# A change to a kernel

A Trainium2 kernel in Tile. Each change is traced through the code before it is run; then its result is given, and at the end why.

## The inputs

From the reference program:

~~~python
D_MODEL = 1024
BATCH = 1
SEQ = 512
DEPTH = 2
DN_HEADS = 8
DN_HEAD_DIM = 128
DN_WIDTH = DN_HEADS * DN_HEAD_DIM
DN_CONV = 4
DN_CHUNK = 64
DA_HEADS = 12
DA_HEAD_DIM = 64
DA_WIDTH = DA_HEADS * DA_HEAD_DIM
DA_PATTERNS = ((128, 1), (512, 4), (2048, 16))
DA_BLOCK = 128
ALIBI_MAX_EXP = 8.0
D_FF = 2816
MACARON_WEIGHT = 0.5
NORM_EPS = 1e-6
N_ADA = 9
IN_SPLITS = (3 * DN_WIDTH, DN_WIDTH, DN_HEADS, DN_HEADS,
             DA_WIDTH, DA_WIDTH, DA_WIDTH, D_MODEL, D_MODEL)
IN_COLS = 3 * DN_WIDTH + DN_WIDTH + 2 * DN_HEADS + 3 * DA_WIDTH + 2 * D_MODEL
kernel_name = "hybrid_deltanet_dilated_attn_macaron_adaln"
_drawn_inputs = setup_inputs
def setup_inputs(seed: int = 0) -> dict:
    key = jax.random.key(seed)
    ks = jax.random.split(key, 24)
    f32 = jnp.float32
    D = D_MODEL
    def nrm(k, shape, scale):
        return jax.random.normal(k, shape, f32) * scale
    x = nrm(ks[0], (BATCH, SEQ, D), 1.0)
    c = nrm(ks[1], (BATCH, D), 1.0)
    ada_w = nrm(ks[2], (DEPTH, D, N_ADA * D), 0.5 * D ** -0.5)
    ada_b = nrm(ks[3], (DEPTH, N_ADA * D), 0.02)
    ln_ffn1 = 1.0 + nrm(ks[4], (DEPTH, D), 0.02)
    ln_mix = 1.0 + nrm(ks[5], (DEPTH, D), 0.02)
    ln_ffn2 = 1.0 + nrm(ks[6], (DEPTH, D), 0.02)
    ffn1_wg = nrm(ks[7], (DEPTH, D, D_FF), D ** -0.5)
    ffn1_wu = nrm(ks[8], (DEPTH, D, D_FF), D ** -0.5)
    ffn1_wd = nrm(ks[9], (DEPTH, D_FF, D), D_FF ** -0.5)
    w_in = nrm(ks[10], (DEPTH, D, IN_COLS), D ** -0.5)
    conv_w = nrm(ks[11], (DEPTH, DN_CONV, 3 * DN_WIDTH), DN_CONV ** -0.5)
    a_log = jnp.log(jax.random.uniform(ks[12], (DEPTH, DN_HEADS), f32, 1.0, 16.0))
    dt = jnp.exp(jax.random.uniform(ks[13], (DEPTH, DN_HEADS), f32,
                                    math.log(1e-3), math.log(1e-1)))
    dt_bias = dt + jnp.log(-jnp.expm1(-dt))
    dn_norm = 1.0 + nrm(ks[14], (DEPTH, DN_HEAD_DIM), 0.02)
    w_a = nrm(ks[15], (DEPTH, DN_WIDTH, D), DN_WIDTH ** -0.5)
    w_b = nrm(ks[16], (DEPTH, DA_WIDTH, D), DA_WIDTH ** -0.5)
    w_o = nrm(ks[17], (DEPTH, D, D), D ** -0.5)
    ffn2_wg = nrm(ks[18], (DEPTH, D, D_FF), D ** -0.5)
    ffn2_wu = nrm(ks[19], (DEPTH, D, D_FF), D ** -0.5)
    ffn2_wd = nrm(ks[20], (DEPTH, D_FF, D), D_FF ** -0.5)
    final_norm = 1.0 + nrm(ks[21], (D,), 0.02)
    return {"x": x, "c": c, "ada_w": ada_w, "ada_b": ada_b,
            "ln_ffn1": ln_ffn1, "ln_mix": ln_mix, "ln_ffn2": ln_ffn2,
            "ffn1_wg": ffn1_wg, "ffn1_wu": ffn1_wu, "ffn1_wd": ffn1_wd,
            "w_in": w_in, "conv_w": conv_w, "a_log": a_log, "dt_bias": dt_bias,
            "dn_norm": dn_norm, "w_a": w_a, "w_b": w_b, "w_o": w_o,
            "ffn2_wg": ffn2_wg, "ffn2_wu": ffn2_wu, "ffn2_wd": ffn2_wd,
            "final_norm": final_norm}
def setup_inputs(seed=0):
    import zlib
    import numpy as np
    out = dict(_drawn_inputs(seed))
    spreads = {}
    factors = {'ln_ffn1': 8.0, 'ln_mix': 8.0, 'ln_ffn2': 8.0, 'dn_norm': 8.0, 'final_norm': 2.75}
    for name, (base, spread) in spreads.items():
        noise = np.random.default_rng([zlib.crc32(name.encode()), seed]).standard_normal(out[name].shape)
        drawn = base * np.exp(spread * noise) if base else spread * noise
        out[name] = __import__('jax').numpy.asarray(drawn.astype(out[name].dtype))
    for name, factor in factors.items():
        out[name] = (out[name] * factor).astype(out[name].dtype)
    return out
~~~

## The kernel

This version passes the check below. Parts that the changes do not touch are left out, as marked.

~~~python
import math
from contextlib import ExitStack
import concourse.bass as bass
import concourse.tile as tile
from concourse import mybir
from concourse._compat import with_exitstack
F32 = mybir.dt.float32
F32R = mybir.dt.float32r
I32 = mybir.dt.int32
AF = mybir.ActivationFunctionType
OP = mybir.AluOpType
AX = mybir.AxisListType
PSUM = bass.MemoryType.PSUM
DRAM = bass.MemoryType.DRAM
L = 2
D = 1024
S = 512
NF = 8
FF = 22
NT = 4
DH = 8
EPS = 1e-6
JOIN = (2, 1, 1, 1, 1, 1, 1, 0)
TAIL = 4
LAT, MARGIN = 150, 200
SUMS, SPREAD = 24, 54
NBIG = 84
AHEAD = 1.75
CHUNKS = ((0, 6), (6, 12), (12, 16), (16, 22))
T_BA = -1
T_DA = 32
T_GA = 50
T_GB = 58
MIX = ([("head", i) for i in range(4)] + [("pair", 0), ("pair", 1), ("head", 4), ("pair", 2), ("head", 5),
                                          ("pair", 3), ("head", 6), ("pair", 4), ("head", 7), ("pair", 5)])
def ffn_order(first):
    seq = [("gu", i) for i in range(first)]
    nxt = first
    for ci, (lo, hi) in enumerate(CHUNKS):
        while nxt < min(hi + 1, FF):
            seq.append(("pair", nxt))
            nxt += 2
        seq.append(("down", ci))
    return seq
def first_gu(l, f):
    return 6 if (l, f) == (0, 0) else 4
@with_exitstack
def trunk(ctx: ExitStack, tc: tile.TileContext, x, c, ada_w, ada_b, ln, w_gu, w_dn, w_in, w_ba, conv_w,
# ... lines 49 to 51 left out
    const = ctx.enter_context(tc.tile_pool(name="const", bufs=1))
    wp = ctx.enter_context(tc.tile_pool(name="wp", bufs=1))
    bigp = ctx.enter_context(tc.tile_pool(name="bigp", bufs=NBIG))
    dnp = ctx.enter_context(tc.tile_pool(name="dnp", bufs=1))
    sp = ctx.enter_context(tc.tile_pool(name="sp", bufs=2))
    psp = ctx.enter_context(tc.tile_pool(name="psp", bufs=8, space=PSUM))
    drp = ctx.enter_context(tc.tile_pool(name="drp", bufs=2, space=DRAM))
    uid = [0]
    def nm(s):
        uid[0] += 1
        return f"{s}_{uid[0]}"
    def big(s, shape=(128, 512), dt=F32):
        return bigp.tile(list(shape), dt, name=nm(s), tag="big")
    def bank(s, shape=(128, 512)):
        return psp.tile(list(shape), F32, name=nm(s), tag="ps")
    def small(s, shape, dt=F32, bufs=2):
        return sp.tile(list(shape), dt, name=nm(s), tag=s, bufs=bufs)
    clock, ready = {"S": 0.0, "D": 0.0}, {}
    est = {"mark": 0.0}
    PRICE = {"V": (66, 1.042), "A": (93, 0.83), "P": (150, 2.1)}
    class Engine:
        def __init__(self, key, engine):
            self.key, self.engine = key, engine
            clock[key] = 0.0
# ... lines 76 to 99 left out
    V, A, P, T = (Engine(k_, e_) for k_, e_ in zip("VAPT", (nc.vector, nc.scalar, nc.gpsimd, nc.tensor)))
    def load(out, in_):
        clock["S"] = max(clock["S"], clock["T"], ready.get(in_.tensor.name, 0.0) + LAT) + 475
        clock["D"] = max(clock["D"], clock["S"] + 650) + 4 * math.prod(out.shape) / 360
        ready[out.tensor.name] = clock["D"] + 500
        est["mark"] = max(est["mark"], clock["D"] + 500)
        nc.sync.dma_start(out=out, in_=in_)
    cm = const.tile([128, 4, 128], F32, name="cm")
    triu, after, ident, onesm = (cm[:, i, :] for i in range(4))
    caT = [None, None]
    h = [big("h") for k in range(NF)]
    sel = const.tile([128, 16], F32, name="sel")
    after_r = const.tile([128, 128], F32R, name="after_r")
    lnt = const.tile([128, 3 * L, NF], F32, name="lnt")
    fin = const.tile([128, NF], F32, name="fin")
    adab = const.tile([128, L, 72], F32, name="adab")
    mod = const.tile([128, L, 72], F32, name="mod")
    acc2 = const.tile([128, L, 72, 2], F32, name="acc2")
    cw = const.tile([128, L, 24, 4], F32, name="cw")
    dnn = const.tile([128, L], F32, name="dnn")
    alog = const.tile([128, L, DH], F32, name="alog")
    dtb = const.tile([128, L, DH], F32, name="dtb")
# ... lines 122 to 124 left out
    def c_load():
        for i in range(2):
            caT[i] = big("ca")
            nc.sync.dma_start(out=caT[i], in_=bass.AP(tensor=c.tensor, offset=c.offset + 512 * i,
                                                      ap=[[0, 128], [1, 512]]))
    def c_silu():
        for i in range(2):
            t = big("ct")
            A.activation(out=t, in_=caT[i], func=AF.Tanh, scale=0.5)
            V.scalar_tensor_tensor(out=caT[i], in0=t, scalar=1.0, in1=caT[i], op0=OP.add, op1=OP.mult)
# ... lines 135 to 156 left out
    def run(lane, gen):
        lanes[lane].append([gen, 0.0])
    def tick():
        for n in lanes:
            step(n)
        ada_tick()
    def drain(*names):
        while any(lanes[n] for n in names):
            t = clock["T"]
            for n in lanes:
                step(n)
            if clock["T"] == t:
                clock["T"] += 100
# ... lines 170 to 208 left out
    st = {"load": 0, "split": 0, "use": 0, "ahead": 3, "lead": 0, "raw": 4}
    raws, splits, sums, pend = {}, {}, {}, []
    ADD_AGE = 3
    def w_load():
# ... lines 213 to 218 left out
        if narrow:
            raws[n] = wp.tile([128, nk, 32], F32, name=nm("wb"), tag="wb", bufs=1)
# ... lines 221 to 239 left out
    def w_add(age=0):
        while pend and pend[0][0] >= age:
            _, out, src = pend.pop(0)
            nc.gpsimd.dma_start(out=out, in_=src, accum_op=OP.add)
        for p in pend:
            p[0] += 1
    def weight(job):
        return 4 if job[1] is None else 1
    def halves(r):
        wh, wl = big("wh", (128, r.shape[1], 128), F32R), big("wl", (128, r.shape[1], 128), F32R)
        A.activation(out=wh, in_=r, func=AF.Copy)
        V.tensor_tensor(out=wl, in0=r, in1=wh.bitcast(F32), op=OP.subtract)
        return wh, wl
    def w_sums(n):
        while st["load"] <= n + 1:
            w_load()
        w_add()
        (a11, a12), (s1, a22) = (raws[i] for i in (n, n + 1))
        s2, s4 = (big(f"ws{i}", (128, 4, 128)) for i in (2, 4))
        P.tensor_tensor(out=s2, in0=s1, in1=a11, op=OP.add)
        P.tensor_tensor(out=s4, in0=a12, in1=s2, op=OP.add)
        sums[n] = [s1, s2, *sums[n], s4]
# ... lines 262 to 268 left out
        for n_, j_ in jobs[st["split"]:st["split"] + 4]:
# ... lines 270 to 292 left out
    def w_fill():
        while len(raws) < st["raw"] and st["load"] < len(units):
            w_load()
    def w_ahead(lead):
        while st["split"] < len(jobs) and st["lead"] < lead:
            w_split()
    def w_get(key, ahead=None, part=None):
        job = jobs[st["use"]]
        ahead = st["ahead"] if ahead is None else ahead
        assert units[job[0]][0] == key and job[1] == part, (units[job[0]][0], key, job, part)
        while st["split"] <= st["use"]:
            if ahead < 0:
                break
            w_split()
        st["use"] += 1
        st["lead"] -= weight(job)
        w_ahead(4 * ahead)
        return splits.pop(job)
    Q = 3
    def mm_list(lst, q=Q):
        for i, (ps, lhsT, rhs, start, stop) in enumerate(lst):
            T.matmul(ps, lhsT=lhsT, rhs=rhs, start=start, stop=stop, skip_group_check=q != Q)
            if i % q == q - 1:
                tick()
    def passes(w, xs, ks, sl=slice(0, S)):
        return ([(w[k][0], xs[k][0][:, sl]) for k in ks] + [(w[k][1], xs[k][0][:, sl]) for k in ks]
                + [(w[k][0], xs[k][1][:, sl]) for k in ks])
    def dense(key, xs):
        w = w_get(key)
        ps = bank("mm")
        lst = passes(w, xs, range(len(xs)))
        mm_list([(ps, a, b, i == 0, i == len(lst) - 1) for i, (a, b) in enumerate(lst)])
        return ps
    def dense_pair(keys, us, ts):
        X, Y, Z = bank("mX"), bank("mY"), bank("mZ")
# ... lines 328 to 330 left out
        def b(k0, sl):
            return [(us[k][0][:, sl], us[k][1][:, sl]) for k in range(k0, k0 + 4)]
        def copy(out, ps):
            A.activation(out=out, in_=ps[:, lo], func=AF.Copy)
        def add(out, ps):
            V.tensor_tensor(out=out, in0=ps[:, lo], in1=out, op=OP.add)
        def copy_add(out, ps):
            copy(c3, ps)
            V.tensor_tensor(out=out, in0=c3, in1=out, op=OP.add)
# ... lines 340 to 349 left out
        return c1, c2
    def dense_late(keys, xs):
        ws = [w_get(k_) for k_ in keys]
        pss = [bank("mm") for _ in keys]
        n = len(xs) - 1
        for w, ps in zip(ws, pss):
            lst = passes(w, xs, range(n))
            mm_list([(ps, a, b, i == 0, False) for i, (a, b) in enumerate(lst)])
        for w, ps in zip(ws, pss):
            lst = passes(w, xs, [n])
            mm_list([(ps, a, b, False, i == 2) for i, (a, b) in enumerate(lst)])
        return pss
# ... lines 362 to 374 left out
    NADA = 4
    def ada_load():
        n = ada["load"]
        if n < len(ada_seq):
            l, col, i = ada_seq[n]
            r = big("ad")
            load(out=r, in_=ada_w[l, col][:, 512 * i:512 * i + 512])
            ada_raw[n] = r
            ada["load"] += 1
    def ada_step(split=False):
        n = ada["pos"]
        while ada["load"] < min(n + (NADA if ada["rate"] > 0 else 1), ada["stop"]):
# ... lines 387 to 397 left out
    def ada_tick():
        if ada["rate"] <= 0 or ada["pos"] >= ada["stop"]:
            return
        ada["cnt"] += ada["rate"]
        while ada["cnt"] >= 1 and ada["pos"] < ada["stop"]:
            ada["cnt"] -= 1
            ada_step()
    def ada_need(l, g):
        sl = slice(8 * g, 8 * g + 8)
        last = max(i for i, (l_, c_, _) in enumerate(ada_seq) if l_ == l and sl.start <= c_ < sl.stop)
        while ada["pos"] <= last:
            ada_step()
        m = mod[:, l, sl]
        V.tensor_tensor(out=m, in0=acc2[:, l, sl, 0], in1=acc2[:, l, sl, 1], op=OP.add)
        V.tensor_tensor(out=m, in0=m, in1=adab[:, l, sl], op=OP.add)
        return m
# ... lines 414 to 424 left out
        for _ in range(iters):
# ... lines 426 to 437 left out
    def rsqrt_small(E, v, n, s):
        for y in rsqrt_ops(E, v, n, s):
            pass
        return y
    nacc = {}
    HALF = [slice(0, 256), slice(256, 512)]
    def norm_sq(k, sl=slice(0, S)):
        if k == 0:
            nacc["t"] = big("acc")
        sq = nacc["t"] if k == 0 else big("sq")
        A.activation(out=sq[:, sl], in_=h[k][:, sl], func=AF.Square)
        def add():
            if k:
                V.tensor_tensor(out=nacc["t"][:, sl], in0=nacc["t"][:, sl], in1=sq[:, sl], op=OP.add)
        return add
    def norm_acc(k, adds):
        adds.append(norm_sq(k))
        if len(adds) > 1:
            adds.pop(0)()
    class Norm:
        def __init__(self, t0, n):
            self.t0, self.n, self.acc = t0, n, nacc["t"]
        def sums(self):
            self.ps = bank("ns")
            self.b = self.ps[:, :128 * self.n] if self.n < NT else bank("nb")
            c0 = 128 * self.n if self.n < NT else 0
            for i in range(self.n):
                t = self.t0 + i
                T.matmul(self.ps[:, c0 + i:c0 + i + 1], lhsT=self.acc[:, 128 * t:128 * t + 128],
                         rhs=onesm[:, 0:1], start=True, stop=True)
            self.src = self.ps[:, c0:c0 + self.n]
        def newton(self):
            v = small("nv", [128, self.n])
            V.tensor_scalar(out=v, in0=self.src, scalar1=1.0 / D, scalar2=EPS, op0=OP.mult, op1=OP.add)
            yield
            it = rsqrt_ops(V, v, self.n, "nr")
            for y in it:
                self.r = y
                yield
        def spread(self):
            for i in range(self.n):
                T.matmul(self.b[:, 128 * i:128 * i + 128], lhsT=self.r[:, i:i + 1].to_broadcast([128, 128]),
                         rhs=ident, start=True, stop=True)
    def gains(l, i):
        sh, sc = ada_need(l, 3 * i), ada_need(l, 3 * i + 1)
        G = small("G", [128, NF], bufs=4)
        V.scalar_tensor_tensor(out=G, in0=sc, scalar=1.0, in1=lnt[:, 3 * l + i, :], op0=OP.add, op1=OP.mult)
        return G, sh
    def u_ops(k, u, sl, b, G, sh, y=None):
        n = sl.stop - sl.start
        y1, y = big("y1"), big("y")[:, :n] if y is None else y[:, sl]
        V.tensor_tensor(out=y1[:, :n], in0=h[k][:, sl], in1=b, op=OP.mult)
        A.activation(out=u[0][:, sl], in_=y1[:, :n], func=AF.Identity, scale=G, bias=sh)
        P.tensor_scalar(out=y, in0=y1[:, :n], scalar1=G, scalar2=sh, op0=OP.mult, op1=OP.add)
        def low():
            V.tensor_tensor(out=u[1][:, sl], in0=y, in1=u[0][:, sl].bitcast(F32), op=OP.subtract)
        return y, low
    def halves_sums(ys):
        lo, hi = HALF
        h12 = dnp.tile([128, 4, 2, 256], F32R, name=nm("th"), tag="MT")
        l12 = dnp.tile([128, 4, 2, 256], F32R, name=nm("tl"), tag="W")
        h34 = [dnp.tile([128, 2, 2, 256], F32R, name=nm("th"), tag=t_) for t_ in ("bt", "R")]
        ts = [[None] * 4 for _ in range(4)]
        l34 = [None] * 4
        def make(k0):
            for k in range(k0, 4, 2):
# ... lines 504 to 507 left out
                E = (P, V)[k0]
# ... lines 509 to 524 left out
    def pull(gen, n=1):
        for _ in range(n):
            next(gen, None)
    def tail(keys, xs, gt, nxt, Gs, adds):
        o0 = NF - len(keys)
        ws = [w_get(k_, ahead=len(keys) - 1 - i) for i, k_ in enumerate(keys)]
# ... lines 531 to 533 left out
        def mms(j, hf):
            lst = passes(ws[j], xs, range(nk), HALF[hf])
            return [(pss[j][:, HALF[hf]], a, b, i == 0, i == len(lst) - 1) for i, (a, b) in enumerate(lst)]
        def upd(j, hf):
            o, sl = o0 + j, HALF[hf]
            V.scalar_tensor_tensor(out=h[o][:, sl], in0=pss[j][:, sl], scalar=gt[:, o:o + 1], in1=h[o][:, sl],
                                   op0=OP.mult, op1=OP.add)
            return norm_sq(o, sl)
# ... lines 542 to 551 left out
        def to(pos):
            nonlocal at
            mm_list(rest[at:pos])
            at = pos
# ... lines 556 to 566 left out
        def scaled(E, k, hf):
            z = zs[4 * hf + k // 2][:, k % 2, :]
            if E is A:
                A.activation(out=z, in_=h[k][:, HALF[hf]], func=AF.Copy, scale=fin[:, k:k + 1])
            else:
                E.tensor_scalar(out=z, in0=h[k][:, HALF[hf]], scalar1=fin[:, k:k + 1], scalar2=None, op0=OP.mult)
        def result(k, b, hf):
            z = zs[4 * hf + k // 2]
            V.tensor_tensor(out=z, in0=z, in1=b[:, None, :].to_broadcast([128, 2, 256]), op=OP.mult)
            nc.sync.dma_start(out=out[k:k + 2, :, HALF[hf]].rearrange("k p s -> p k s"), in_=z)
# ... lines 577 to 604 left out
        us = [(big("uh", dt=F32R), big("ul", dt=F32R)) for _ in range(NF)]
        narrow = [k_[0] == "in" and k_[2] == T_BA for k_ in nxt[2]]
        ys = {}
        yt = [big("y") for _ in range(NF)] if not any(narrow) else [None] * NF
        def first(k, hf):
            for w, p, thin in zip(nws, pn, narrow):
                if thin:
                    for j in range(k - 3, k + 1) if k % 4 == 3 else ():
                        c = slice(32 * (j % 4), 32 * (j % 4) + 32)
                        T.matmul(p[c, HALF[hf]], lhsT=w[:, j, :], rhs=ys.pop(j),
                                 start=j < 4, stop=j >= 4)
                else:
                    for part in range(2):
                        T.matmul(p[:, HALF[hf]], lhsT=w[k][part], rhs=us[k][0][:, HALF[hf]],
                                 start=k == 0 and part == 0, stop=False)
        def late(hf):
            return [(p[:, HALF[hf]], w[k][0], us[k][1][:, HALF[hf]], False, k == NF - 1)
                    for w, p, thin in zip(nws, pn, narrow) if not thin for k in range(NF)]
        def uo(k, hf):
            ys[k], low = u_ops(k, us[k], HALF[hf], (n0, n1)[hf].b, G[:, k:k + 1], sh[:, k:k + 1], yt[k])
            return low
        g1 = n1.newton()
        low = None
        for k in range(NF):
            nlow = uo(k, 0)
            if k == 1:
                adds.append(upd(TAIL - 1, 1))
                adds.pop(0)()
            if k == 2:
                adds.pop(0)()
            if k >= 4:
                pull(g1)
# ... lines 637 to 663 left out
    def start(l, keys):
# ... lines 665 to 667 left out
        def loads(k):
            if k < NF:
                ada_load()
                ada_load()
                for _ in range(JOIN[k]):
                    w_load()
                ada_load()
                ada_load()
# ... lines 676 to 693 left out
        def y1():
            if len(y1s) < NF:
                t = big("y1")
                V.tensor_tensor(out=t, in0=h[len(y1s)], in1=nm_.b, op=OP.mult)
                y1s.append(t)
        def mm(j, q, part, x):
            T.matmul(pss[j], lhsT=ws[j][q][part], rhs=us[q][x], start=q == part == x == 0,
                     stop=q == NF - 1 and x == 1)
        def joining(k):
            for _ in range(JOIN[k]):
                w_split(load=False)
                ws.append(w_get(keys[len(ws)], ahead=-1))
        def scales(k):
            for _ in range(2):
                ada_step(split=True)
        scales(0)
        for k in range(NF):
# ... lines 711 to 750 left out
            for j in range(now):
                mm(j, k, 0, 1)
        A.activation(out=after_r, in_=after, func=AF.Copy)
        V.tensor_tensor(out=sel, in0=ident[:, 0:16], in1=ident[:, 32:48], op=OP.add)
        for g in (64, 96):
# ... lines 756 to 759 left out
    def split(y, s):
        hi, lo = big(s + "h", dt=F32R), big(s + "l", dt=F32R)
        A.activation(out=hi, in_=y, func=AF.Copy)
        V.tensor_tensor(out=lo, in0=y, in1=hi.bitcast(F32), op=OP.subtract)
        return hi, lo
    def ffn(l, f, us, pss, ts, nxt):
        act = {}
        st.update(ahead=AHEAD, raw=4)
        ada.update(rate=0.13, stop=min(len(ada_seq), 144 * l + 96 * f + 80))
        if (l, f) != (0, 0):
            ada["rate"] = 0.0
            c_load()
            def late():
                for _ in range(24):
                    yield False
                c_silu()
                ada["rate"] = 0.13
            run("post", late())
        seq = ffn_order(first_gu(l, f))
        def gate(cs, done):
            for c_, sign in zip(cs, (0.5, -0.5)):
                t = big("t")
                A.activation(out=t, in_=c_, func=AF.Tanh, scale=sign)
                yield
                V.scalar_tensor_tensor(out=c_, in0=t, scalar=1.0, in1=c_, op0=OP.add, op1=OP.mult)
                done.append(c_)
                yield
        def product(i, gs, done, ups):
            for j, (c_, y) in enumerate(zip(gs, ups)):
                while len(done) <= j:
                    yield False
                V.tensor_tensor(out=y, in0=c_, in1=y, op=OP.mult)
                yield
                act[i + j] = split(y, "a")
                yield
# ... lines 795 to 797 left out
        for (pg, _), t in zip(there, tanhs):
            A.activation(out=t, in_=pg, func=AF.Tanh, scale=0.5)
        for (pg, pu), t, y in zip(there, tanhs, ys):
            V.scalar_tensor_tensor(out=t, in0=t, scalar=1.0, in1=pg, op0=OP.add, op1=OP.mult)
            V.tensor_tensor(out=y, in0=t, in1=pu, op=OP.mult)
        for i, y in enumerate(ys):
            act[i] = split(y, "a")
        for kind, i in seq[len(there):]:
# ... lines 806 to 822 left out
            else:
# ... lines 824 to 828 left out
                lo, hi = CHUNKS[i]
                xs = [act.pop(j) for j in range(lo, hi)]
                last = i == len(CHUNKS) - 1
                st["ahead"] = 4 if last else AHEAD
                if last:
                    ada["rate"] = 0.0
# ... lines 835 to 837 left out
                while o < (NF - TAIL if last else NF):
                    if last and o:
                        st["ahead"] = 3 + o
                    if last and o == 0:
                        pd = dense_late([("dn", l, f, i, q) for q in range(3)], xs)
                    else:
                        pd = [dense(("dn", l, f, i, o), xs)]
                    for p in pd:
                        V.scalar_tensor_tensor(out=h[o], in0=p, scalar=gt[:, o:o + 1], in1=h[o],
# ... lines 847 to 849 left out
                        o += 1
        return tail([("dn", l, f, i, q) for q in range(NF - TAIL, NF)], xs, gt, nxt, Gs, adds)
    def mixer(l, us, pss, _, nxt):
        hd = {}
        sc = {}
        def g_chain(pba):
            ba = big("ba")
            A.activation(out=ba, in_=pba, func=AF.Copy)
            yield
            pt = bank("bat", [128, NT, 16])
            for t in range(NT):
                T.matmul(pt[:, t, :], lhsT=ba[:, 128 * t:128 * t + 128], rhs=sel, start=True, stop=True)
            yield
            eb = small("eb", [128, NT, DH])
            A.activation(out=eb, in_=pt[:, :, :DH], func=AF.Exp, scale=-1.0)
            xa = small("xa", [128, NT, DH])
            V.tensor_tensor(out=xa, in0=pt[:, :, DH:], in1=dtb[:, l:l + 1, :].to_broadcast([128, NT, DH]),
                            op=OP.add)
            na = small("na", [128, NT, DH])
            V.scalar_tensor_tensor(out=na, in0=xa, scalar=-1.0, in1=xa, op0=OP.mult, op1=OP.min)
            V.tensor_scalar(out=xa, in0=xa, scalar1=0.0, scalar2=None, op0=OP.max)
            ea = small("ea", [128, DH])
            A.activation(out=ea, in_=alog[:, l, :], func=AF.Exp)
            en = small("en", [128, NT, DH])
            A.activation(out=en, in_=na, func=AF.Exp)
            P.tensor_scalar(out=eb, in0=eb, scalar1=1.0, scalar2=None, op0=OP.add)
            P.tensor_scalar(out=ea, in0=ea, scalar1=-1.0, scalar2=None, op0=OP.mult)
            yield
            beta = small("beta", [128, NT, DH])
            V.reciprocal(out=beta, in_=eb)
            dn_ = small("dn_", [128, NT, DH])
            P.tensor_scalar(out=dn_, in0=en, scalar1=2.0, scalar2=None, op0=OP.add)
            yield
            V.reciprocal(out=dn_, in_=dn_)
            P.tensor_tensor(out=en, in0=en, in1=dn_, op=OP.mult)
            P.tensor_tensor(out=dn_, in0=en, in1=en, op=OP.mult)
            p = small("pl", [128, NT, DH])
            P.tensor_scalar(out=p, in0=dn_, scalar1=2.0 / 15, scalar2=2.0 / 13, op0=OP.mult, op1=OP.add)
            for n in (11, 9, 7, 5, 3, 1):
                P.tensor_tensor(out=p, in0=p, in1=dn_, op=OP.mult)
                P.tensor_scalar(out=p, in0=p, scalar1=2.0 / n, scalar2=None, op0=OP.add)
            P.tensor_tensor(out=p, in0=p, in1=en, op=OP.mult)
            P.tensor_tensor(out=p, in0=p, in1=xa, op=OP.add)
            g = small("g", [128, NT, DH])
            P.tensor_tensor(out=g, in0=p, in1=ea[:, None, :].to_broadcast([128, NT, DH]), op=OP.mult)
            yield
            pg = bank("gs", [128, 3, NT, DH])
            for i, m in enumerate((triu, after, onesm)):
                T.matmul(pg[:, i], lhsT=m, rhs=g, start=True, stop=True)
            yield
            ex = small("ex", [128, 3, NT, DH])
            A.activation(out=ex, in_=pg, func=AF.Exp)
            neg = small("neg", [128, NT, DH])
            V.tensor_scalar(out=neg, in0=ex[:, 0], scalar1=-1.0, scalar2=None, op0=OP.mult)
            gh, gl = small("gh", [128, NT, DH], F32R), small("gl", [128, NT, DH], F32R)
            A.activation(out=gh, in_=g, func=AF.Copy)
            P.tensor_tensor(out=gl, in0=g, in1=gh.bitcast(F32), op=OP.subtract)
            sc.update(beta=beta, g=(gh, gl), eg=ex[:, 0], ed=ex[:, 1], el=ex[:, 2], neg=neg)
        def qkv(kind, hh, ps):
            base = {"q": 0, "k": 8, "v": 16}[kind]
            w = cw[:, l, base + hh, :]
            y = big("cy")
            A.activation(out=y, in_=ps, func=AF.Copy, scale=w[:, 3:4])
            yield
            for j in range(1, 4):
# ... lines 915 to 928 left out
        def head_prep(hh, MT, i, ds_m):
            while ("v", hh) not in hd or "neg" not in sc or (hh >= 4 and "inv" not in hd):
                yield False
            kT, qT, vT, sqq = hd["k", hh], hd["q", hh], hd["v", hh], hd.pop(("sqq", hh))
            pk = bank("pk", [128, NT, 128])
            for t in range(NT):
# ... lines 935 to 941 left out
            A.activation(out=sqk, in_=pk, func=AF.Square)
            kt = big("kt", (128, NT, 128))
            A.activation(out=kt, in_=pk, func=AF.Copy)
            ss = small("ss", [128, 2 * NT])
            V.tensor_reduce(out=ss[:, :NT], in_=sqk, axis=AX.X, op=OP.add)
# ... lines 947 to 952 left out
            pd = bank("pd", [128, NT, 128])
            for i_, g in enumerate(gu):
                T.matmul(pd, lhsT=after_r, rhs=g, start=i_ == 0, stop=i_ == 1)
            P.tensor_scalar(out=ss, in0=ss, scalar1=4 * EPS, scalar2=None, op0=OP.add)
# ... lines 957 to 969 left out
            E = big("E", (128, NT, 128))
# ... lines 971 to 979 left out
            hd["vt", hh] = vt
            P.tensor_tensor(out=kt, in0=kt, in1=ced.unsqueeze(2).to_broadcast([128, NT, 128]), op=OP.mult)
            hd["kt", hh] = kt
            yield
            pm = bank("pm", [128, NT, 128])
# ... lines 985 to 1001 left out
        def inverse(MT, W, ds_m, second):
            while second and "scan" not in hd:
                yield False
            bt = dnp.tile([64, 32, 32], F32, name=nm("bt"), tag="bt")
            R = dnp.tile([64, 32, 32], F32, name=nm("R"), tag="R")
# ... lines 1007 to 1012 left out
            for j in range(31):
                n, m = 31 - j, j + 1
                tmp = dnp.tile([64, 256], F32, name=nm("tmp"), tag="tmp")
# ... lines 1016 to 1020 left out
            RT = dnp.tile([64, 32, 32], F32, name=nm("RT"), tag="bt")
# ... lines 1022 to 1024 left out
            for src in (R, RT):
                ds_ = drp.tile([4, 16, 32, 32], F32, name=nm("ds"), tag="ds2")
# ... lines 1027 to 1029 left out
            X = dnp.tile([128, 16, 64], F32, name=nm("X"), tag="R")
            P.memset(X, 0.0)
            yield
            for ds_, dst, wide in zip(dss, (X, W), (False, True)):
                for b in range(4):
                    c0 = 32 * b if wide else 32 * (b % 2)
# ... lines 1036 to 1044 left out
            Y = big("Y", (128, 16, 32))
            A.activation(out=Y[32:64], in_=py[32:64], func=AF.Copy)
            V.tensor_copy(out=Y[96:128], in_=py[96:128])
            yield
# ... lines 1049 to 1059 left out
            for s in (0, 64):
                A.activation(out=X[s + 32:s + 64, :, 0:32], in_=p1[s + 32:s + 64], func=AF.Copy, scale=-1.0)
                V.tensor_scalar(out=W[s:s + 32, :, s + 32:s + 64], in0=p2[s:s + 32], scalar1=-1.0,
                                scalar2=None, op0=OP.mult)
            yield
            Ys = []
            for q in range(2):
# ... lines 1067 to 1073 left out
                Y = big("Y2", (128, 8, 64))
                (A.activation(out=Y[64:128], in_=py[64:128], func=AF.Copy) if q == 0 else
                 V.tensor_copy(out=Y[64:128], in_=py[64:128]))
                Ys.append(Y)
            yield
            for q in range(2):
# ... lines 1080 to 1083 left out
                yield
                (A.activation(out=W[0:64, 8 * q:8 * q + 8, 64:128], in_=pw[0:64], func=AF.Copy, scale=-1.0)
                 if q == 0 else
                 V.tensor_scalar(out=W[0:64, 8 * q:8 * q + 8, 64:128], in0=pw[0:64], scalar1=-1.0,
                                 scalar2=None, op0=OP.mult))
            yield
        def scan(heads, W):
            st_ = None
            n = len(heads)
            for t in range(NT):
                tt = slice(128 * t, 128 * t + 128)
                if t:
                    p1 = bank("p1", [128, 4, 128])
                    for i, hh in enumerate(heads):
                        T.matmul(p1[:, i, :], lhsT=hd["k", hh][:, tt], rhs=st_[:, i, :], start=True, stop=True)
                    yield
                    R = big("R", (128, 4, 128))
                    for i, hh in enumerate(heads):
                        V.scalar_tensor_tensor(out=R[:, i, :], in0=p1[:, i, :], scalar=sc["neg"][:, t, hh:hh + 1],
                                               in1=hd["vt", hh][:, t, :], op0=OP.mult, op1=OP.add)
                    po = bank("po", [128, 4, 128])
                    for i, hh in enumerate(heads):
                        T.matmul(po[:, i, :], lhsT=hd["q", hh][:, tt], rhs=st_[:, i, :], start=True, stop=True)
                    yield
                pw = bank("pw", [128, 4, 128])
                for i, hh in enumerate(heads):
                    T.matmul(pw[:, i, :], lhsT=W[:, 4 * i + t, :],
                             rhs=R[:, i, :] if t else hd["vt", hh][:, t, :], start=True, stop=True)
                if t:
                    o = big("o", (128, 4, 128))
                    for i, hh in enumerate(heads):
                        A.activation(out=o[:, i, :], in_=po[:, i, :], func=AF.Copy,
                                     scale=sc["eg"][:, t, hh:hh + 1])
                yield
                w = big("w", (128, 4, 128))
                A.activation(out=w, in_=pw, func=AF.Copy)
                yield
                if t < NT - 1:
                    pst = bank("pst", [128, 4, 128])
                    for i, hh in enumerate(heads):
                        T.matmul(pst[:, i, :], lhsT=hd["kt", hh][:, t, :], rhs=w[:, i, :], start=True, stop=True)
                    yield
                    new = big("st", (128, 4, 128))
                    if t == 0:
                        A.activation(out=new, in_=pst, func=AF.Copy)
                    else:
                        for i, hh in enumerate(heads):
                            V.scalar_tensor_tensor(out=new[:, i, :], in0=st_[:, i, :],
                                                   scalar=sc["el"][:, t, hh:hh + 1], in1=pst[:, i, :],
                                                   op0=OP.mult, op1=OP.add)
                    st_ = new
                po2 = bank("po2", [128, 4, 128])
                for i, hh in enumerate(heads):
                    T.matmul(po2[:, i, :], lhsT=hd["qk", hh][:, t, :], rhs=w[:, i, :], start=True, stop=True)
                yield
                if t:
                    V.tensor_tensor(out=o, in0=o, in1=po2, op=OP.add)
                else:
                    o = big("o", (128, 4, 128))
                    A.activation(out=o, in_=po2, func=AF.Copy)
                hd["o", heads[0], t] = o
                sq = big("osq", (128, 4, 128))
# ... lines 1146 to 1153 left out
            rq = small("rqs", [128, 4, NT])
            for i, hh in enumerate(heads):
                P.tensor_copy(out=rq[:, i, :], in_=hd["rq", hh])
            ss = hd["ss", h0]
# ... lines 1158 to 1165 left out
            for t in range(NT):
                o = hd["o", h0, t]
                V.tensor_tensor(out=o, in0=o, in1=ro[:, :, t:t + 1].to_broadcast([128, 4, 128]), op=OP.mult)
                if h0 == 0:
                    yield
                    od = drp.tile([128, 4, 128], F32, name=nm("od"), tag="od", bufs=4)
# ... lines 1172 to 1174 left out
        def post(heads):
            if heads[0] == 0:
# ... lines 1177 to 1179 left out
                    hd["o", 0, t] = o
                yield
            for i, hh in enumerate(heads):
                pt = bank("pt", [128, NT, 128])
                for t in range(NT):
                    T.transpose(pt[:, t, :], hd["o", heads[0], t][:, i, :], ident)
                yield
                y = big("oy")
                V.scalar_tensor_tensor(out=y, in0=pt.rearrange("p a b -> p (a b)"), scalar=dnh[:, :],
                                       in1=hd["z", hh], op0=OP.mult, op1=OP.mult)
                hd["oa", hh] = split(y, "oa")
                yield
        def heads2(ps, kd):
            mine, other = (slice(0, 64), slice(64, 128)), (slice(64, 128), slice(0, 64))
            hi = [big(kd + "c", dt=F32R) for a in range(2)]
            for a in range(2):
                A.activation(out=hi[a][mine[a]], in_=ps[mine[a]], func=AF.Copy)
            if kd == "aq":
                rest = big(kd + "r", dt=F32R)
                for a in range(2):
                    V.tensor_tensor(out=rest[mine[a]], in0=ps[mine[a]], in1=hi[a][mine[a]].bitcast(F32),
                                    op=OP.subtract)
                for a in range(2):
                    load(out=hi[a][other[a]].bitcast(F32), in_=rest[mine[a]].bitcast(F32))
                return hi, None
            lo = [big(kd + "l", dt=F32R) for a in range(2)]
            for a in range(2):
                V.tensor_tensor(out=lo[a][mine[a]], in0=ps[mine[a]], in1=hi[a][mine[a]].bitcast(F32),
                                op=OP.subtract)
            for x in (hi, lo):
                for a in range(2):
                    load(out=x[a][other[a]].bitcast(F32), in_=x[a][mine[a]].bitcast(F32))
            return hi, lo
        def attn():
            def bias(p):
                if "al" not in pr.setdefault(p, {}):
                    pr[p]["al"] = [big("al") for a in range(2)]
                    for a in range(2):
                        load(out=pr[p]["al"][a], in_=alibi[2 * p + a])
            items = [(p, qt, a) for p in range(6) for qt in range(NT) for a in range(2)]
            N = len(items)
            pr, it = {}, {}
            for i in range(N + 5):
                if 4 <= i < N + 4:
                    x = it[i - 4]
                    x["PT"] = big("PT", (128, NT, 128))
                    n_ = items[i - 4][1] + 1
                    A.activation(out=x["PT"][:, :n_, :], in_=x["pT"][:, :n_, :], func=AF.Copy)
                if 1 <= i < N + 1:
                    p, qt, a = items[i - 1]
                    x, n = it[i - 1], (qt + 1) * 128
                    ps, sn, mx = x["s"], big("sn"), small("mx", [128, 1])
                    V.tensor_tensor_reduce(out=sn[:, :n], in0=ps[:, :n], in1=pr[p]["al"][a][:, 512 - n:],
                                           op0=OP.add, op1=OP.min, scale=-0.125, scalar=3.0e38, accum_out=mx)
                    ls, rl = small("ls", [128, 1]), small("rl", [128, 1])
                    A.activation(out=sn[:, :n], in_=sn[:, :n], func=AF.Exp, scale=-1.0, bias=mx, accum_out=ls)
                    V.reciprocal(out=rl, in_=ls)
                    V.tensor_scalar(out=sn[:, :n], in0=sn[:, :n], scalar1=rl, scalar2=None, op0=OP.mult)
                    x["sn"] = sn
                yield [it[i - 3]["sn"]] if 3 <= i < N + 3 else False
                if 3 <= i < N + 3:
                    p, qt, a = items[i - 3]
                    x = it[i - 3]
                    x["pT"] = bank("aT", [128, NT, 128])
                    for kt in range(qt + 1):
                        T.transpose(x["pT"][:, kt, :], x["sn"][:, kt * 128:kt * 128 + 128], ident)
                both = 5 <= i < N + 5 and items[i - 5][2] == 1
                yield [it[i - 5]["PT"]] if both else False
                if both:
                    p, qt, _ = items[i - 5]
                    xs, r = (it.pop(i - 6), it.pop(i - 5)), pr[p]
                    if qt == 0:
                        r["ob"] = bank("ob")
                    for kt in range(qt + 1):
                        for a, x in enumerate(xs):
                            T.matmul(r["ob"][64 * a:64 * a + 64, qt * 128:qt * 128 + 128],
                                     lhsT=r["v"][:, kt, 64 * a:64 * a + 64], rhs=x["PT"][:, kt, :],
                                     start=kt == 0, stop=kt == qt)
                    if qt == NT - 1:
                        if p < 5:
                            o_ = big("ob")
                            A.activation(out=o_, in_=r["ob"], func=AF.Copy)
                        else:
                            o_ = split(r["ob"], "ob")
                        hd["ob", p] = o_
                if i < N:
                    p, qt, a = items[i]
                    if (qt, a) == (NT - 1, 0) and p < 5:
                        bias(p + 1)
                    if (qt, a) == (0, 0):
                        while ("av", p) not in hd:
                            yield False
                        yield [hd["av", p], *hd["aq", p][0], *hd["ak", p][0], *hd["ak", p][1]]
                        r = pr.setdefault(p, {})
                        bias(p)
                        pv = bank("pav", [128, NT, 128])
                        for t in range(NT):
                            T.transpose(pv[:, t, :], hd["av", p][:, 128 * t:128 * t + 128], ident)
                        r["v"] = big("avt", (128, NT, 128))
                        A.activation(out=r["v"], in_=pv, func=AF.Copy)
                    n = (qt + 1) * 128
                    ps = bank("as")
                    qs = slice(qt * 128, n)
                    for j in range(2):
                        T.matmul(ps[:, :n], lhsT=hd["aq", p][0][a][:, qs], rhs=hd["ak", p][j][a][:, :n],
                                 start=j == 0, stop=j == 1)
                    it[i] = {"s": ps}
                yield [it[j][n_] for j, n_ in ((i, "s"), (i - 3, "pT")) if 0 <= j < N]
        st.update(ahead=2, raw=3)
        dnh = small("dnh", [128, 1])
        V.tensor_scalar(out=dnh, in0=dnn[:, l:l + 1], scalar1=0.5, scalar2=None, op0=OP.mult)
        run("dn0", g_chain(pss.pop(0)))
        hs = drp.tile([NF, 128, S], F32, name=nm("hs"), tag="hs")
        for k in range(NF):
            nc.gpsimd.dma_start(out=hs[k], in_=h[k])
        grp = {}
        for kind, i in MIX:
            if kind == "head":
                if i % 4 == 0:
                    grp = dict(MT=dnp.tile([128, 16, 128], F32, name=nm("MT"), tag="MT"),
                               W=dnp.tile([128, 16, 128], F32, name=nm("W"), tag="W"),
                               ds=drp.tile([4, 16, 32, 32], F32, name=nm("dsm"), tag="dsm"))
                for kd, base in (("k", 8), ("q", 0), ("v", 16)):
                    ps = pss.pop(0) if pss else dense(("in", l, base + i), us)
                    run("post", qkv(kd, i, ps))
                lane = f"dn{i // 4}"
                run(lane, head_prep(i, grp["MT"], i % 4, grp["ds"]))
                if i % 4 == 3:
                    run(lane, inverse(grp["MT"], grp["W"], grp["ds"], i > 4))
                    run(lane, scan(list(range(i - 3, i + 1)), grp["W"]))
            else:
                for b, kd in enumerate(("aq", "ak", "av")):
                    ps = dense(("in", l, T_DA + 6 * b + i), us)
                    if kd == "av":
                        hd[kd, i] = big(kd)
                        A.activation(out=hd[kd, i], in_=ps, func=AF.Copy)
                    else:
                        hd[kd, i] = heads2(ps, kd)
                if i == 0:
                    run("at", attn())
        sg = []
        for o in range(8):
            if o == 7:
                obs = [split(hd["ob", p], "ob") for p in range(4)]
            ps = dense(("in", l, T_GB + o), us)
            t = big("sg")
            A.activation(out=t, in_=ps, func=AF.Tanh, scale=0.5)
            sg.append(t)
        drain("at")
        obs += [split(hd["ob", 4], "ob"), hd["ob", 5]]
        c_load()
        c_silu()
        ada.update(rate=0.18, stop=144 * l + 128)
        for o in range(8):
            ps = dense(("b", l, o), obs)
# ... lines 1335 to 1365 left out
        o = 0
        st["ahead"] = 4
        while o < NF - TAIL:
            if o:
                st["ahead"] = 3 + o
            pd = (dense_late([("o", l, q) for q in range(3)], ms) if o == 0 else [dense(("o", l, o), ms)])
            for p in pd:
# ... lines 1373 to 1383 left out
def kernel(x, c, ada_w, ada_b, ln_ffn1, ln_mix, ln_ffn2, ffn1_wg, ffn1_wu, ffn1_wd, w_in, conv_w,
# ... lines 1385 to 1389 left out
    ins = {k: np.asarray(v) for k, v in dict(
        x=x, c=c, ada_w=ada_w, ada_b=ada_b, wg1=ffn1_wg, wu1=ffn1_wu, wd1=ffn1_wd, wg2=ffn2_wg,
        wu2=ffn2_wu, wd2=ffn2_wd, w_in=w_in, w_a=w_a, w_b=w_b, w_o=w_o).items()}
    def cols(w):
        l_, k_, m_ = w.shape
        return np.ascontiguousarray(
            w.reshape(l_, k_ // 128, 128, m_ // 128, 128).transpose(0, 3, 2, 1, 4)).reshape(
                l_, m_ // 128, 128, k_)
    def per_part(v):
        v = np.asarray(v)
        v = v.reshape(v.shape[:-1] + (v.shape[-1] // 128, 128))
        return np.ascontiguousarray(np.moveaxis(v, -1, 0))
# ... lines 1402 to 1408 left out
    for f in range(2):
        for i, nme in enumerate("gu"):
            gu[:, f, :, i] = cols(ins[f"w{nme}{f + 1}"])
    arrays["w_gu"] = gu
# ... lines 1413 to 1422 left out
    arrays["dn_norm"] = np.ascontiguousarray(np.asarray(dn_norm).T)
    for n_ in ("w_a", "w_b", "w_o"):
        arrays[n_] = cols(ins[n_])
    arrays["final_norm"] = per_part(final_norm)
    i_ = np.arange(128)[:, None]
# ... lines 1428 to 1434 left out
    arrays["cmask"] = np.ascontiguousarray(np.stack(
        [j_[:, None] <= j_[None, :], j_[:, None] > j_[None, :], np.eye(128), np.ones((128, 128))],
        axis=1).astype(f32))
    nc = _bacc.Bacc("TRN2", target_bir_lowering=False, num_devices=1)
    feed, args = {}, []
    for name, a in arrays.items():
        a = np.ascontiguousarray(a)
        feed[f"in_{name}_dram"] = a
        args.append(nc.dram_tensor(f"in_{name}_dram", a.shape, mybir.dt.from_np(a.dtype), kind="ExternalInput").ap())
    args.append(nc.dram_tensor("out_0_dram", (NF, 128, S), F32, kind="ExternalOutput").ap())
# ... lines 1445 to 1453 left out
~~~

## The check

Each version is built for the chip and then run in the instruction-level simulator with its race detector on. The run must end, and the outputs must be finite and agree with the reference within bounds. A version can fail by a data race, a semaphore race, a deadlock, NaN or inf, wrong values, a read of memory that it has not written, or a refusal by the build. The simulator fills memory that was never written with NaN and refuses most reads of bytes that still belong to an earlier tile. Tile gives a tile its slot at its first write; tiles of one tag take their slots in the order in which the code first writes them, while other ready work may be reordered; a deadlock over slots is found when the kernel is built. The race detector takes semaphore waits and drains, with what follows from them, as order. Queue order serves between TensorE's matmuls and transposes, except in the row-tile case below; on another engine it does not order a compute instruction's write after an earlier compute instruction's read, whatever the distance. It also counts as data races, when nothing orders them, two engines on one PSUM bank and 32-partition quadrant, reads included; two matmuls from different row tiles of one tiling mode into one bank and quadrant; and two Pool instructions in which different Q7 cores both read or both write the same 16 partitions, the cores being counted from each operand's start partition. A wait on an engine's compute instruction covers its earlier compute instructions. Most reads of SBUF or PSUM bytes last written under another tensor's name are refused, padding included.

## Change 1, to the kernel above

~~~diff
--- before.py
+++ after.py
@@ -1222,9 +1222,13 @@
             for i in range(N + 5):
                 if 4 <= i < N + 4:
                     x = it[i - 4]
-                    x["PT"] = big("PT", (128, NT, 128))
-                    n_ = items[i - 4][1] + 1
-                    A.activation(out=x["PT"][:, :n_, :], in_=x["pT"][:, :n_, :], func=AF.Copy)
+                    p, qt, a = items[i - 4]
+                    if qt % 2 == 0:
+                        pr[p]["PT", a] = [big("PT", (128, 2, 256)) for _ in range(qt // 2 + 1)]
+                    for j, t in enumerate(pr[p]["PT", a]):
+                        n_ = min(2, qt + 1 - 2 * j)
+                        A.activation(out=t[:, :n_, 128 * (qt % 2):128 * (qt % 2) + 128],
+                                     in_=x["pT"][:, 2 * j:2 * j + n_, :], func=AF.Copy)
                 if 1 <= i < N + 1:
                     p, qt, a = items[i - 1]
                     x, n = it[i - 1], (qt + 1) * 128
@@ -1243,17 +1247,19 @@
                     x["pT"] = bank("aT", [128, NT, 128])
                     for kt in range(qt + 1):
                         T.transpose(x["pT"][:, kt, :], x["sn"][:, kt * 128:kt * 128 + 128], ident)
-                both = 5 <= i < N + 5 and items[i - 5][2] == 1
-                yield [it[i - 5]["PT"]] if both else False
+                both = 5 <= i < N + 5 and items[i - 5][1] % 2 == 1 and items[i - 5][2] == 1
+                yield pr[items[i - 5][0]]["PT", 1] if both else False
                 if both:
                     p, qt, _ = items[i - 5]
-                    xs, r = (it.pop(i - 6), it.pop(i - 5)), pr[p]
-                    if qt == 0:
+                    r = pr[p]
+                    if qt == 1:
                         r["ob"] = bank("ob")
                     for kt in range(qt + 1):
-                        for a, x in enumerate(xs):
-                            T.matmul(r["ob"][64 * a:64 * a + 64, qt * 128:qt * 128 + 128],
-                                     lhsT=r["v"][:, kt, 64 * a:64 * a + 64], rhs=x["PT"][:, kt, :],
+                        q0 = 128 * (kt == qt)
+                        for a in range(2):
+                            T.matmul(r["ob"][64 * a:64 * a + 64, qt * 128 - 128 + q0:qt * 128 + 128],
+                                     lhsT=r["v"][:, kt, 64 * a:64 * a + 64],
+                                     rhs=r["PT", a][kt // 2][:, kt % 2, q0:],
                                      start=kt == 0, stop=kt == qt)
                     if qt == NT - 1:
                         if p < 5:
~~~

### Trace

1. The diff by place.
- Stage 4 (`if 4 <= i < N + 4`): `x["PT"]`, one `[128, 4, 128]` tile per item, becomes a list `pr[p]["PT", a]` of `[128, 2, 256]` F32 tiles, tag "big". It is made on even `qt` and filled in column halves by `A.activation` from the PSUM bank "aT".
- Stage 5 condition: `both` now also needs odd `qt`. The yield names `pr[...]["PT", 1]`.
- Stage 5 body: the `it.pop` calls go. `r["ob"]` is taken at `qt == 1`. The matmuls write up to 256 columns of `ob` and read `r["PT", a][kt // 2][:, kt % 2, q0:]`.

2. Sizes and legality. A `[128, 2, 256]` F32 tile takes 2 × 256 × 4 = 2048 bytes per partition, the same as the default "big" shape (128, 512), so the slot size does not grow. The activation reads `x["pT"][:, 2*j:2*j+n_, :]`, shape [128, n_, 128], and writes `t[:, :n_, 128*(qt%2):...]`, also [128, n_, 128]. The shapes match, and ScalarE may read PSUM. The matmul's moving operand is at most 128 × 256 and its output at most 256 fp32 columns of one bank. Legal.

3. Which columns are written, for one (p, a).
- `qt=0`: one tile; j=0, n_=min(2,1)=1, columns 0:128 of row 0.
- `qt=1`: same tile; n_=2, columns 128:256 of rows 0 and 1. Row 1, columns 0:128 stays unwritten.
- `qt=2`: two new tiles; tile 0 rows 0 and 1, columns 0:128; tile 1 row 0, columns 0:128.
- `qt=3`: tile 0 rows 0 and 1, columns 128:256; tile 1 rows 0 and 1, columns 128:256.

The reads wanted for `qt=1` are kt=0 at q0=0 (row 0, 0:256) and kt=1 at q0=128 (row 1, 128:256). For `qt=3` they are kt=0,1,2 in full and kt=3 at 128:256. Each is covered if the list read is the list of that pair, so the masked hole is never touched by design.

4. Output side. For `qt=1` the output slice is `qt*128-128+q0 : qt*128+128`, that is 0:256 for kt=0 and 128:256 for kt=1. For `qt=3` it is 256:512, then 384:512. `start` at kt=0 clears the bank's bits on the quadrants written and sets them on the columns written, and later kt accumulate. By the Trainium skill's PSUM page, `first_mm` clears bits and not data, so at `qt=3` the finished columns 0:256 keep their values. Head a=0 uses partitions 0:64 and a=1 uses 64:128, which are different quadrants, so the two open groups do not clear each other. K is 128 in both, so there is one row tile. This place closes.

5. Does the list that stage 5 reads still belong to its pair? `items` runs p, then qt, then a. For p=0 the indices are 0:(0,0,0), 1:(0,0,1), 2:(0,1,0), 3:(0,1,1), 4:(0,2,0), 5:(0,2,1), 6:(0,3,0), 7:(0,3,1), 8:(1,0,0). By hand:
- i=4: stage 4 on item 0 makes `pr[0]["PT",0]` = [A0].
- i=5: item 1 makes `pr[0]["PT",1]` = [B0]. Stage 5 sees item 0; `both` is False.
- i=6: item 2 writes A0, columns 128:256.
- i=7: item 3 writes B0, columns 128:256. Stage 5 sees item 2, a=0; False.
- i=8: stage 4 on item 4 = (0,2,0). `if qt % 2 == 0` holds, so `pr[0]["PT", 0]` is rebound to [A1, A2]. The activations write A1 rows 0 and 1, columns 0:128, and A2 row 0, columns 0:128. Later in the same trip stage 5 sees item 3 = (0,1,1), so `both` is True.

The stage-4 block stands at the top of the loop body, above the stage-5 block. So at i=8 the name `r["PT", 0]` already means [A1, A2].

6. Following that to the read. At i=8, `p, qt, _ = items[3]` gives p=0, qt=1. For kt=0, q0=0, a=0, `rhs=r["PT", a][kt // 2][:, kt % 2, q0:]` is A1[:, 0, 0:256]. Of those columns, 0:128 were just written for query tile 2, and 128:256 have no earlier write. Their writer is item 6 = (0,3,0) at `128 * (qt % 2)`, which stage 4 reaches only at i=10. For kt=1, q0=128 the operand is A1[:, 1, 128:256], entirely unwritten.

7. Could the scheduler cure it? The write at i=10 comes after the matmul in program order, so Tile records it as a write after that read and it stays behind. The intervening `yield pr[items[i - 5][0]]["PT", 1]` waits on B0, which belongs to a=1 and does not restore A0. `x` is no longer used for PT, so nothing holds A0 either. The read is fixed by Python name binding, independent of timing.

8. Does the other list share the fault? For a=1 at i=8, `pr[0]["PT",1]` is still [B0]; item 5 rebinds it at i=9, after the read. At i=12, item 7 = (0,3,1) is consumed while stage 4 handles item 8 = (1,0,0), which rebinds `pr[1]`, not `pr[0]`. So `qt=3` is sound for both heads. The fault is a=0 at `qt=1`, for each of the six pairs p in both layers.

9. What do the unwritten bytes hold? A1 takes a slot of the "big" tag, whose 84 slots have already served the first ffn and the mixer's projections, each writing 2048-byte tiles. The half of each row not yet written under A1's name therefore most likely still carries an earlier tile's bytes, and the check refuses such a read. Had the slot never been used, the bytes would be NaN, still a read of unwritten memory.

10. Remaining places. The loop variables `p, qt, a` that stage 4 now sets are all reassigned in each later block before use, and `bias(p)` runs under `p, qt, a = items[i]`. `pr[p]` exists before stage 4, because the first trip of each p calls `pr.setdefault`. Dropping `it.pop` only keeps Python references; the final yield reads `it[j]` for j=i and j=i-3, which exist. A0 has writers and no reader, and its release depends only on those writers, so no slot cycle appears from it. The bank "ob" is taken at `qt == 1`, the first `both` trip of each p.

11. Weighing. The read of A1, columns 128:256, at i=8 is certain on every schedule and occurs in layer 0, long before any output could be compared. It also uses the wrong query tile's probabilities in columns 0:128, but the refused read is met first. The forecast is a stop on a read of bytes not written under that tile.

Verdict before the run: it reads memory that it has not written, or goes out of bounds (chance of passing: 2 in 100).

### Result

The version read memory that it had not written, or went out of bounds.

~~~text
RuntimeError: Attempt to read data for sbuf tensor PT_1384_6118 (id: 1246) accessed memory that's potentially conflicting with
  - akl_1256_5696 (line 64, id: 1146)
~~~

## Trying a fix

Steps 5 and 6 found this: `PT_1384_6118` (id 1246) fits the new A1, whose unwritten columns still hold bytes of `akl_1256_5696` (id 1146), a low half from `heads2`. A repair must keep query tiles 0-1 and 2-3 under separate names, so `qt // 2` joins each key.

~~~diff
--- before.py
+++ after.py
@@ -1225,6 +1225,6 @@
                     p, qt, a = items[i - 4]
                     if qt % 2 == 0:
-                        pr[p]["PT", a] = [big("PT", (128, 2, 256)) for _ in range(qt // 2 + 1)]
-                    for j, t in enumerate(pr[p]["PT", a]):
+                        pr[p]["PT", a, qt // 2] = [big("PT", (128, 2, 256)) for _ in range(qt // 2 + 1)]
+                    for j, t in enumerate(pr[p]["PT", a, qt // 2]):
                         n_ = min(2, qt + 1 - 2 * j)
                         A.activation(out=t[:, :n_, 128 * (qt % 2):128 * (qt % 2) + 128],
@@ -1249,5 +1249,5 @@
                         T.transpose(x["pT"][:, kt, :], x["sn"][:, kt * 128:kt * 128 + 128], ident)
                 both = 5 <= i < N + 5 and items[i - 5][1] % 2 == 1 and items[i - 5][2] == 1
-                yield pr[items[i - 5][0]]["PT", 1] if both else False
+                yield pr[items[i - 5][0]]["PT", 1, items[i - 5][1] // 2] if both else False
                 if both:
                     p, qt, _ = items[i - 5]
@@ -1260,5 +1260,5 @@
                             T.matmul(r["ob"][64 * a:64 * a + 64, qt * 128 - 128 + q0:qt * 128 + 128],
                                      lhsT=r["v"][:, kt, 64 * a:64 * a + 64],
-                                     rhs=r["PT", a][kt // 2][:, kt % 2, q0:],
+                                     rhs=r["PT", a, qt // 2][kt // 2][:, kt % 2, q0:],
                                      start=kt == 0, stop=kt == qt)
                     if qt == NT - 1:
~~~

At i=8 the write makes key (0, 1) while the matmuls read key (0, 0), whose tile is filled over every column read. Up to five PT tiles are now live at once, few beside 84 slots. The remaining risk is the accumulation group whose last matmul stops only the upper 128 columns: a group check could object. The written bits themselves give the right sums, so passing is the likelier outcome. Chance of passing: 82 in 100.

The patched version passed the check.

The run confirms the forecast: keys with `qt // 2` end the refused read, outputs agree and no group check objected; it was not run on a chip. The patch cures the fault and keeps the change's 256-column matmuls. It gives up only the early release of the first a=0 tile, now read at i=8. Every hunk serves the one key. The "must" before the patch is too strict: by the code, placing the stage-5 block ahead of the stage-4 block in the loop body would also read the old list before it is rebound (not run). No printed place shows the same slip.

## Why change 1 failed

The rule that decides the case, a refused read of bytes that still belong to an earlier tile, comes from the check and the message. In the kernel before the change, `it[i]["PT"]` was keyed by item, so no later query tile could rebind it.

A chip would be harmed too: by the code, the matmul would multiply query tile 2's probabilities and leftover bytes (not run).

The trace in hindsight. Steps 5 and 6 decided it: the trips i=4 to i=8 run by hand showed the name rebound one stage before its last reader, and their items and trips hold when recounted.

The result settles step 9's open doubt: the slot was not fresh. Step 9's "most likely" was an inference from 84 reused slots, and the message bears it out. The wrong query tile's probabilities in columns 0:128, noted in step 11, have the same cause, and the patched version does not have them. Step 7's reading of the yield as a wait rests on left-out lines (`step`), but the verdict does not depend on it.

To carry over. When a change moves a tile from a per-item key to a key shared by several items of a software-pipelined loop, list the trip at which the key is rebound and the trip of its last read, and compare the blocks' order within one trip.
